# Stored expert outputs: the weighted add moves from GpSimd to VectorE with a second landing buffer, and the first scatter unit is peeled out of the dynamic loop

A Trainium2 kernel in raw Bass, reviewed for correctness before it was run.

## The reference

~~~python
import math
import jax, jax.numpy as jnp
from jax import lax
import numpy as np
D_MODEL = 1024
BATCH = 1
SEQ = 256
DEPTH = 2
N_MIXERS = 2
N_META = 16
Q_BLOCK = 128
SB_HEADS = 16
SB_HEAD_DIM = D_MODEL // SB_HEADS
DIFF_HEAD_DIM = 64
DIFF_HEADS = D_MODEL // (2 * DIFF_HEAD_DIM)
ROPE_THETA = 10000.0
D_FF = 2816
N_EXPERTS = 8
TOP_K = 2
D_FF_EXPERT = 3584
NORM_EPS = 1e-6
N_SB = (DEPTH + 1) // 2
N_DIFF = DEPTH // 2
N_DENSE = (DEPTH + 1) // 2
N_MOE = DEPTH // 2
kernel_name = "hybrid_stickbreaking_diffattn_moe"
def _rmsnorm(x, g):
    xf = x.astype(jnp.float32)
    y = xf * lax.rsqrt(jnp.mean(xf * xf, axis=-1, keepdims=True) + NORM_EPS)
    return (y * g.astype(jnp.float32)).astype(x.dtype)
def _sweep_query_blocks(block_fn, q):
    b, l = q.shape[0], q.shape[1]
    rest = q.shape[2:]
    n_blk = (l - N_META) // Q_BLOCK
    o_meta = block_fn(q[:, :N_META], jnp.arange(N_META, dtype=jnp.int32))
    q_real = jnp.moveaxis(q[:, N_META:].reshape((b, n_blk, Q_BLOCK) + rest), 1, 0)
    pos = N_META + jnp.arange(n_blk * Q_BLOCK, dtype=jnp.int32).reshape(n_blk, Q_BLOCK)
    o_real = lax.map(lambda a: block_fn(a[0], a[1]), (q_real, pos))
    o_real = jnp.moveaxis(o_real, 0, 1)
    o_real = o_real.reshape((b, n_blk * Q_BLOCK) + o_real.shape[3:])
    return jnp.concatenate([o_meta, o_real], axis=1)
def _stick_breaking_mixer(h, w_qkv, w_o):
    b, l, _ = h.shape
    q, k, v = jnp.split(h @ w_qkv, 3, axis=-1)
    q = q.reshape(b, l, SB_HEADS, SB_HEAD_DIM)
    k = k.reshape(b, l, SB_HEADS, SB_HEAD_DIM)
    v = v.reshape(b, l, SB_HEADS, SB_HEAD_DIM)
    scale = SB_HEAD_DIM ** -0.5
    k_pos = jnp.arange(l, dtype=jnp.int32)
    def block(qb, q_pos):
        z = jnp.einsum('bqhd,bkhd->bhqk', qb, k).astype(jnp.float32) * scale
        strict = k_pos[None, :] < q_pos[:, None]
        log_beta = jax.nn.log_sigmoid(z)
        log_keep = jnp.where(strict, jax.nn.log_sigmoid(-z), 0.0)
        log_keep_after = lax.cumsum(log_keep, axis=3, reverse=True) - log_keep
        a = jnp.where(strict, jnp.exp(log_beta + log_keep_after), 0.0)
        return jnp.einsum('bhqk,bkhd->bqhd', a.astype(v.dtype), v)
    o = _sweep_query_blocks(block, q)
    return o.reshape(b, l, D_MODEL) @ w_o
def _rope_tables(l):
    inv = ROPE_THETA ** (-jnp.arange(0, DIFF_HEAD_DIM, 2, dtype=jnp.float32) / DIFF_HEAD_DIM)
    ang = jnp.arange(l, dtype=jnp.float32)[:, None] * inv[None, :]
    return jnp.cos(ang), jnp.sin(ang)
def _apply_rope(x, cos, sin):
    c = cos[:, None, None, :]
    s = sin[:, None, None, :]
    xf = x.astype(jnp.float32)
    x1, x2 = jnp.split(xf, 2, axis=-1)
    return jnp.concatenate([x1 * c - x2 * s, x2 * c + x1 * s], axis=-1).astype(x.dtype)
def _diff_mixer(h, w_qkv, w_o, subln_g, lq1, lk1, lq2, lk2, lambda_init):
    b, l, _ = h.shape
    q, k, v = jnp.split(h @ w_qkv, 3, axis=-1)
    q = q.reshape(b, l, DIFF_HEADS, 2, DIFF_HEAD_DIM)
    k = k.reshape(b, l, DIFF_HEADS, 2, DIFF_HEAD_DIM)
    v = v.reshape(b, l, DIFF_HEADS, 2 * DIFF_HEAD_DIM)
    cos, sin = _rope_tables(l)
    q = _apply_rope(q, cos, sin)
    k = _apply_rope(k, cos, sin)
    lam = (jnp.exp(jnp.sum(lq1.astype(jnp.float32) * lk1.astype(jnp.float32)))
           - jnp.exp(jnp.sum(lq2.astype(jnp.float32) * lk2.astype(jnp.float32)))
           + lambda_init)
    scale = DIFF_HEAD_DIM ** -0.5
    k_pos = jnp.arange(l, dtype=jnp.int32)
    def block(qb, q_pos):
        s = jnp.einsum('bqhcd,bkhcd->bhcqk', qb, k).astype(jnp.float32) * scale
        causal = k_pos[None, :] <= q_pos[:, None]
        p = jax.nn.softmax(jnp.where(causal, s, -jnp.inf), axis=-1)
        w = p[:, :, 0] - lam * p[:, :, 1]
        return jnp.einsum('bhqk,bkhe->bqhe', w.astype(v.dtype), v)
    o = _sweep_query_blocks(block, q)
    o = _rmsnorm(o, subln_g) * (1.0 - lambda_init)
    return o.reshape(b, l, D_MODEL) @ w_o
def _swiglu(x, w_gate, w_up, w_down):
    return (jax.nn.silu(x @ w_gate) * (x @ w_up)) @ w_down
def _moe(h, w_router, w_gate, w_up, w_down):
    b, l, d = h.shape
    x = h.reshape(b * l, d)
    logits = (x @ w_router).astype(jnp.float32)
    top_v, top_i = lax.top_k(logits, TOP_K)
    gates = jax.nn.softmax(top_v, axis=-1)
    combine = jnp.sum(jax.nn.one_hot(top_i, N_EXPERTS, dtype=jnp.float32) * gates[..., None], axis=1)
    out = jnp.zeros_like(x)
    for e in range(N_EXPERTS):
        out = out + combine[:, e:e + 1].astype(x.dtype) * _swiglu(x, w_gate[e], w_up[e], w_down[e])
    return out.reshape(b, l, d)
def setup_inputs(seed: int = 0) -> dict:
    key = jax.random.key(seed)
    ks = jax.random.split(key, 20)
    f32 = jnp.float32
    def w(k, shape, fan_in):
        return jax.random.normal(k, shape, f32) * (fan_in ** -0.5)
    return {
        "x": jax.random.normal(ks[0], (BATCH, SEQ, D_MODEL), f32),
        "meta_tokens": jax.random.normal(ks[1], (N_META, D_MODEL), f32),
        "norm_gains": 1.0 + 0.05 * jax.random.normal(ks[2], (DEPTH, 2, D_MODEL), f32),
        "sb_w_qkv": w(ks[3], (N_SB, D_MODEL, 3 * D_MODEL), D_MODEL),
        "sb_w_o": w(ks[4], (N_SB, D_MODEL, D_MODEL), D_MODEL),
        "diff_w_qkv": w(ks[5], (N_DIFF, D_MODEL, 3 * D_MODEL), D_MODEL),
        "diff_w_o": w(ks[6], (N_DIFF, D_MODEL, D_MODEL), D_MODEL),
        "diff_subln": 1.0 + 0.05 * jax.random.normal(ks[7], (N_DIFF, 2 * DIFF_HEAD_DIM), f32),
        "diff_lambda_q1": 0.1 * jax.random.normal(ks[8], (N_DIFF, DIFF_HEAD_DIM), f32),
        "diff_lambda_k1": 0.1 * jax.random.normal(ks[9], (N_DIFF, DIFF_HEAD_DIM), f32),
        "diff_lambda_q2": 0.1 * jax.random.normal(ks[10], (N_DIFF, DIFF_HEAD_DIM), f32),
        "diff_lambda_k2": 0.1 * jax.random.normal(ks[11], (N_DIFF, DIFF_HEAD_DIM), f32),
        "ffn_w_gate": w(ks[12], (N_DENSE, D_MODEL, D_FF), D_MODEL),
        "ffn_w_up": w(ks[13], (N_DENSE, D_MODEL, D_FF), D_MODEL),
        "ffn_w_down": w(ks[14], (N_DENSE, D_FF, D_MODEL), D_FF),
        "moe_router": w(ks[15], (N_MOE, D_MODEL, N_EXPERTS), D_MODEL),
        "moe_w_gate": w(ks[16], (N_MOE, N_EXPERTS, D_MODEL, D_FF_EXPERT), D_MODEL),
        "moe_w_up": w(ks[17], (N_MOE, N_EXPERTS, D_MODEL, D_FF_EXPERT), D_MODEL),
        "moe_w_down": w(ks[18], (N_MOE, N_EXPERTS, D_FF_EXPERT, D_MODEL), D_FF_EXPERT),
        "final_norm": 1.0 + 0.05 * jax.random.normal(ks[19], (D_MODEL,), f32),
    }
def reference(x, meta_tokens, norm_gains, sb_w_qkv, sb_w_o, diff_w_qkv, diff_w_o, diff_subln,
              diff_lambda_q1, diff_lambda_k1, diff_lambda_q2, diff_lambda_k2,
              ffn_w_gate, ffn_w_up, ffn_w_down, moe_router, moe_w_gate, moe_w_up, moe_w_down,
              final_norm):
    b = x.shape[0]
    meta = jnp.broadcast_to(meta_tokens.astype(x.dtype)[None], (b, N_META, x.shape[-1]))
    h = jnp.concatenate([meta, x], axis=1)
    for i in range(DEPTH):
        j = i // N_MIXERS
        hn = _rmsnorm(h, norm_gains[i, 0])
        if i % N_MIXERS == 0:
            h = h + _stick_breaking_mixer(hn, sb_w_qkv[j], sb_w_o[j])
        else:
            lambda_init = 0.8 - 0.6 * math.exp(-0.3 * i)
            h = h + _diff_mixer(hn, diff_w_qkv[j], diff_w_o[j], diff_subln[j],
                                diff_lambda_q1[j], diff_lambda_k1[j],
                                diff_lambda_q2[j], diff_lambda_k2[j], lambda_init)
        hn = _rmsnorm(h, norm_gains[i, 1])
        if i % 2 == 0:
            h = h + _swiglu(hn, ffn_w_gate[j], ffn_w_up[j], ffn_w_down[j])
        else:
            h = h + _moe(hn, moe_router[j], moe_w_gate[j], moe_w_up[j], moe_w_down[j])
    h = _rmsnorm(h, final_norm)
    return h[:, N_META:]
_drawn_inputs = setup_inputs
def setup_inputs(seed=0):
    import zlib
    import numpy as np
    out = dict(_drawn_inputs(seed))
    spreads = {}
    factors = {'diff_lambda_k1': 8.0, 'diff_lambda_q2': 8.0}
    for name, (base, spread) in spreads.items():
        noise = np.random.default_rng([zlib.crc32(name.encode()), seed]).standard_normal(out[name].shape)
        drawn = base * np.exp(spread * noise) if base else spread * noise
        out[name] = __import__('jax').numpy.asarray(drawn.astype(out[name].dtype))
    for name, factor in factors.items():
        out[name] = (out[name] * factor).astype(out[name].dtype)
    return out
~~~

## The kernel before

This version passed the check below.

Parts that the change does not touch are left out, as marked.

~~~python
import math
from contextlib import ExitStack
import numpy as np
import concourse.bass as bass
from concourse import mybir
F32 = mybir.dt.float32
F32R = mybir.dt.float32r
I32 = mybir.dt.int32
ALU = mybir.AluOpType
ACT = mybir.ActivationFunctionType
AX_X = mybir.AxisListType.X
P = 128
D = 1024
KD = D // P
META = 16
SEQ = 256
L = META + SEQ
HD = 64
SB_HEADS = D // HD
DIFF_HEADS = D // (2 * HD)
FF = 2816
NF = FF // P
E = 8
FE = 3584
EPS = 1e-6
LAMBDA_INIT = 0.8 - 0.6 * math.exp(-0.3)
SCALE = HD ** -0.5
MASKED = -1e30
CHUNK = 4096
WIDE = CHUNK // KD
HALF = WIDE // P * P
QT = SEQ // P
BANK = 512
# ... lines 34 to 36 left out
KEY_TILES = (KT0, KT1, KT2)
SCW = KT1[1] + KT1[2]
DIAG = KT2[2] + P
PAIRS = SB_HEADS // 2
SCORES = (2, 4)
PV_BANK, VT_BANK = 6, 7
C_SB_QKV = 0
C_SB_O = PAIRS
C_UP = C_SB_O + 2
N_UP = -(-FF // WIDE)
C_DOWN = C_UP + 2 * N_UP
N_DOWN = -(-NF // 4)
C_D_QKV = C_DOWN + N_DOWN
C_D_O = C_D_QKV + DIFF_HEADS
C_MOE = C_D_O + 2
FC = FE // WIDE
CPU = 3 * FC
PIECES = 2 * CPU
PIECE = CHUNK // 2
RAW_SLOTS, SPLIT_SLOTS = 7, 3
MAX_UNITS = E + 3
STORED = E - 1
SUMS = (4, 7, 5, 6)
O_BANKS = (0, 1, 2, 3, VT_BANK, SCORES[1], SCORES[1] + 1, PV_BANK)
BACKS = (0, 1, 4, 3, 5, 6, 2, 0)
D_SCORES, DV_BANK, TURN_BANK, WT_BANK, DO_BANK = 2, 4, 5, 6, 7
D_O_BANKS = (0, 0, 1, 1, DV_BANK, DV_BANK, D_SCORES, D_SCORES)
SHORT = P + META
PLACES = SEQ + 2 * E
LOG_EXP = "natural_log_exp_and_others"
SILU = "silu_and_others"
SQRT = "sqrt_and_others"
# ... lines 69 to 98 left out
def build(nc, x, meta, gains, sb_qkv, sb_o, d_qkv, d_o, subln, lq1, lk1, lq2, lk2,
# ... lines 100 to 102 left out
    with ctx:
        def sb(name, shape, dt=F32, where=ctx):
            return where.enter_context(nc.sbuf_tensor(name, shape, dt))
        def sem(name):
            return ctx.enter_context(nc.semaphore(name))
        ps = ctx.enter_context(nc.psum_tensor("ps", [P, 8, BANK], F32))
# ... lines 109 to 125 left out
        xn3 = xn[:].rearrange("p (k t) -> p k t", t=L)
        flat = hT[:].rearrange("p k t -> p (k t)")
        slot_rows = xn[:, D:2 * D]
        token_slots = nc.dram_tensor("token_slots", (MAX_UNITS * P, D), F32)[:]
        output_slots = nc.dram_tensor("output_slots", ((STORED + 1) * P, D), F32)[:]
        nd = DIFF_HEADS * SEQ
        def phase(make):
            with ExitStack() as own:
                return make(own)
        def parts(own):
            return (sb("xh", [P, KD * L + P - META], F32R, where=own),
                    sb("xl", [P, KD * L + P - META], F32R, where=own))
        def layer0(own):
# ... lines 139 to 144 left out
            for name in ("soft", "att"):
                b[name] = sb(name, [P, 2, SCW], where=own)
            with ExitStack() as early:
                b["tokens"] = sb("tokens", [P, 3, D], where=early)
            for name in ("oh", "ol"):
# ... lines 150 to 166 left out
        def experts(own):
            b = {}
            for name, shape in (("tok", [P, QT, D]), ("sil", [P, BANK]), ("act", [P, BANK]), ("y", [P, D]),
                                ("pick", [P, QT, P])):
                b[name] = sb(name, shape, where=own)
            for name, width in (("payT", SEQ), ("gh", KD * P), ("gl", KD * P), ("eah", 2 * BANK), ("eal", 2 * BANK)):
                b[name] = sb(name, [P, width], F32R, where=own)
            for name, shape in (("acc", [P, QT, D]), ("rank", [P, 2, QT, E, E]), ("lgT", [E, SEQ]), ("r", [P, 10, QT, E]),
                                ("one", [P, 8, QT]), ("pos", [P, QT, 12]), ("gate", [P, QT, 12]),
                                ("over", [P, 20, E]), ("unit_f", [P, 16]), ("place", [P, 10, E]), ("row_f", [P, 8])):
                b[name] = sb(name, shape, where=own)
            b["unit_i"] = sb("unit_i", [1, 16], I32, where=own)
            b["row_i"] = sb("row_i", [P, 8], I32, where=own)
            return b
        xh, xl = phase(parts)
        sq3, raw_more = phase(lambda own: (sb("sq3", [P, 4 * BANK], where=own), sb("raw_more", [P, PIECE], where=own)))
        sb("overlay", [P, 2 * (KD * L + P - META)])
        b0, bf, b1, bm = phase(layer0), phase(feed_forward), phase(layer1), phase(experts)
        tokens_in, vec_rows = b0["tokens"], b0["vec_rows"]
        neg_from, neg_ones, ident_r = (b0["stick"][:, i * P:(i + 1) * P] for i in range(3))
        strict = b0["stick"][:, 3 * P:3 * P + DIAG]
        probs = xn[:].rearrange("p (a j t) -> p a j t", a=2, j=4)
        causal, cos, sin = (b1["con"][:, i * L:(i + 1) * L] for i in range(3))
        soft_row = b0["soft"][:].rearrange("p a b -> p (a b)")
        raw_landed = [sem(f"raw_landed{i}") for i in range(3)]
        piece_landed = [sem(f"piece_landed{i}") for i in range(RAW_SLOTS)]
        wh_ready, wl_ready = sem("wh_ready"), sem("wl_ready")
        wh_used, w_used = sem("wh_used"), sem("w_used")
        base_in, stick_in = sem("base_in"), sem("stick_in")
# ... lines 196 to 224 left out
        counted, lgT_ev, logit_turned, tok_scaled = sem("counted"), sem("lgT_ev"), sem("logit_turned"), sem("tok_scaled")
        pick_ready, gathered, gh_ready, gl_ready = sem("pick_ready"), sem("gathered"), sem("gh_ready"), sem("gl_ready")
        esil_ready, eprod_ready = sem("esil_ready"), sem("eprod_ready")
        eT_done, eah_ready, eal_ready = sem("eT_done"), sem("eah_ready"), sem("eal_ready")
        payT_done, payT_ev = sem("payT_done"), sem("payT_ev")
        half_done, y_low = sem("half_done"), sem("y_low")
        y_ev, sc_done, acc_done = sem("y_ev"), sem("sc_done"), sem("acc_done")
        fin_sq, fin_root, fin_ready = sem("fin_sq"), sem("fin_root"), sem("fin_ready")
        fin_part, fin_gained, fin_scaled = sem("fin_part"), sem("fin_gained"), sem("fin_scaled")
        pool_step, zero_rows = sem("pool_step"), sem("zero_rows")
        spread_in, slots_in, slots_used = sem("spread_in"), sem("slots_in"), sem("slots_used")
        gates_ready, y_stored, y_free = sem("gates_ready"), sem("y_stored"), sem("y_free")
        fetched, pooled = sem("fetched"), sem("pooled")
        def cols(w, i):
            return w[:, WIDE * i:min(WIDE * (i + 1), w.shape[1])].rearrange("(k p) n -> p k n", p=P)
        def rows(w, i):
            return w[WIDE * i:min(WIDE * (i + 1), w.shape[0]), :].rearrange("(k p) n -> p k n", p=P)
        by_pair = sb_qkv[0].rearrange("(k p) (s g n) -> g s p k n", p=P, s=3, n=P)
        by_head = d_qkv[0].rearrange("(k p) (s g n) -> g s p k n", p=P, s=3, n=P)
        sources = [by_pair[i] for i in range(PAIRS)] + [cols(sb_o[0], i) for i in range(2)]
        for i in range(N_UP):
            sources += [cols(ffn_gate[0], i), cols(ffn_up[0], i)]
        sources += [rows(ffn_down[0], i) for i in range(N_DOWN)]
        sources += [by_head[i] for i in range(DIFF_HEADS)] + [cols(d_o[0], i) for i in range(2)]
        assert len(sources) == C_MOE
# ... lines 250 to 252 left out
        unit_chunks = [("g", 0), ("u", 0)]
        for i in range(1, FC):
            unit_chunks += [("g", i), ("u", i), ("d", i - 1)]
        unit_chunks += [("d", FC - 1)]
        at = {c: j for j, c in enumerate(unit_chunks)}
        def raw_piece(p):
# ... lines 259 to 262 left out
        def half_of(parts_, i):
            return parts_[:, i % 2 * BANK:(i % 2 + 1) * BANK]
        def split_piece(w, p):
            slot = p % SPLIT_SLOTS
# ... lines 267 to 282 left out
        def _(sp):
# ... lines 284 to 289 left out
            for c, src in enumerate(sources):
# ... lines 291 to 293 left out
                if c in by_three:
                    dst = dst.rearrange("p (k s n) -> p k s n", s=3, n=P)
                    for part_ in range(3):
                        sp.dma_start(dst[:, :, part_], src[part_]).then_inc(raw_landed[c % 3], 16)
                else:
                    dst = dst.rearrange("p (k n) -> p k n", n=src.shape[2])
# ... lines 300 to 331 left out
        def _(pool):
# ... lines 333 to 335 left out
            pool.wait_ge(w_used, 4)
            for u in range(1, STORED + 1):
                pool.dma_start(token_slots[u * P:(u + 1) * P, :], c_zero).then_inc(zero_rows, 16)
            pool.dma_start(output_slots[STORED * P:(STORED + 1) * P, :], c_zero).then_inc(zero_rows, 16)
            pool.wait_ge(w_used, C_D_QKV)
            pool.dma_start(b1["con"][:], c_diff).then_inc(diff_in, 16)
            pool.wait_ge(logit_done, 1)
            pool.wait_ge(back_done, 8)
            pool.dma_start(xn[:, 0:D], final_norm[None, :].to_broadcast([P, D])).then_inc(gain_in, 16)
            steps = [0]
            def step(ins):
# ... lines 347 to 357 left out
            for t in range(QT):
                step(pool.tensor_scalar(place[:, 2 + t], bm["pos"][:, t, 0:E], P + 0.5, None, ALU.is_gt))
                step(pool.tensor_tensor(place[:, 2 + t], place[:, 2 + t], there, ALU.mult))
                step(pool.tensor_tensor(place[:, 2 + t], place[:, 2 + t], bm["pos"][:, t, 0:E], ALU.add))
                step(pool.tensor_tensor(place[:, 2 + t], place[:, 2 + t], here, ALU.add))
                for choice in range(2):
                    step(pool.tensor_tensor(place[:, 4 + 2 * t + choice], place[:, 2 + t], r[:, 2 if choice == 0 else 5, t],
                                            ALU.mult))
            for half in (4, 2):
                step(pool.tensor_tensor(place[:, 4:8, 0:half], place[:, 4:8, 0:half], place[:, 4:8, half:2 * half], ALU.add))
            step(pool.tensor_tensor(row_f[:, 0:4], place[:, 4:8, 0], place[:, 4:8, 1], ALU.add))
            step(pool.tensor_scalar(row_f[:, 4:8], row_f[:, 0:4], float(STORED * P), None, ALU.min))
            step(pool.tensor_copy(row_i[:], row_f[:]))
            def token_row(c):
                return bass.IndirectOffsetOnAxis(ap=row_i[:, c:c + 1], axis=0)
            pool.wait_ge(zero_rows, 16 * (STORED + 1))
            pool.wait_ge(tok_scaled, 2 * QT)
            for t in range(QT):
                for choice in range(2):
                    pool.indirect_dma_start(token_slots, token_row(2 * t + choice), bm["tok"][:, t, :], None).then_inc(spread_in, 16)
            pool.wait_ge(spread_in, 64)
            pool.nop().then_inc(y_free, 1)
            for u in range(1, STORED + 1):
                if u >= 2:
                    pool.wait_ge(slots_used, u - 1)
                pool.dma_start(slot_rows, token_slots[u * P:(u + 1) * P, :]).then_inc(slots_in, 16)
                pool.wait_ge(y_ev, 2 * u + 2)
                pool.dma_start(output_slots[(u - 1) * P:u * P, :], bm["y"][:]).then_inc(y_stored, 16)
                pool.wait_ge(y_stored, 16 * u)
                pool.nop().then_inc(y_free, 1 if u < STORED else 1 + MAX_UNITS)
            pool.wait_ge(gates_ready, 1)
            pool.wait_ge(acc_ev, 4)
            for t in range(QT):
                for choice in range(2):
                    pool.indirect_dma_start(flat[:, choice * D:(choice + 1) * D], None, output_slots,
                                            token_row(4 + 2 * t + choice)).then_inc(fetched, 16)
                pool.wait_ge(fetched, 32 * (t + 1))
                for choice in range(2):
                    part_ = flat[:, choice * D:(choice + 1) * D]
                    step(pool.tensor_scalar(part_, part_, bm["one"][:, 6 + choice, t:t + 1], None, ALU.mult))
                    step(pool.tensor_tensor(bm["acc"][:, t, :], bm["acc"][:, t, :], part_, ALU.add))
            pool.nop().then_inc(pooled, 1)
        @block.scalar
        def _(act):
            def split_high(c):
                act.wait_ge(raw_landed[c % 3], landed(c))
                if c >= 2:
                    act.wait_ge(wh_used, c - 1)
                    act.wait_ge(wl_ready, c - 1)
                n = size[c]
                act.copy(wh[:, c % 2, 0:n], raw[:, c % 3, 0:n]).then_inc(wh_ready, 1)
            def split_high_half(c, half):
                if half == 0:
                    act.wait_ge(raw_landed[c % 3], landed(c))
# ... lines 412 to 622 left out
            act.wait_ge(gap_ready, 1)
            act.activation(bm["one"][:, 5, :], bm["one"][:, 4, :], ACT.Exp).then_inc(gap_exp, 1)
            act.preload_act_table_set(SILU)
            gathered_high(1)
            unit_split(0, 2)
            def output_out(u):
                act.wait_ge(w_used, u * PIECES + C_MOE)
                act.wait_ge(y_free, u)
                for h in range(2):
                    act.copy(bm["y"][:, h * BANK:(h + 1) * BANK], ps[:, 2 + h, :]).then_inc(y_ev, 1)
            act.nop().then_inc(y_ev, 2)
            act.nop().then_inc(payT_ev, STORED)
            def scale_tokens(n):
                act.wait_ge(rsT_scaled, 1)
                part_ = bm["tok"][:, n % 2, n // 2 * BANK:(n // 2 + 1) * BANK]
                act.mul(part_, part_, rsT[:, n % 2:n % 2 + 1]).then_inc(tok_scaled, 1)
            def unit_body(u, scatter, first=False):
                def turned_high(i):
                    act.wait_ge(eT_done, u * FC + i + 1)
                    act.copy(half_of(bm["eah"], i), ps[:, 4, :]).then_inc(eah_ready, 1)
                for j, (kind, i) in enumerate(unit_chunks):
                    if 2 * j + 3 < PIECES:
                        unit_split(u, 2 * j + 3)
                    if kind == "d" and i + 1 < FC:
                        turned_high(i + 1)
                    if 2 * j + 4 < PIECES:
                        unit_split(u, 2 * j + 4)
                    if (kind, i) == ("g", 1):
                        turned_high(0)
                    if kind == "g":
                        act.wait_ge(w_used, u * PIECES + C_MOE + 2 * j + 2)
                        if i:
                            act.wait_ge(eprod_ready, u * FC + i)
                        act.activation(bm["sil"][:], ps[:, 0, :], ACT.Silu).then_inc(esil_ready, 1)
                    if kind == "d" and i + 1 < FC:
                        if scatter and i + 1 == 3:
                            act.wait_ge(payT_done, u + 1)
                            act.copy(bm["payT"][:], ps[:, 7, 0:SEQ]).then_inc(payT_ev, 1)
                        if not scatter and i + 1 == FC - 1:
                            gathered_high(u + 2)
                    if first and j < 2:
                        scale_tokens(2 * j)
                        scale_tokens(2 * j + 1)
            unit_body(0, False, first=True)
            with act.Fori(1, STORED) as u:
                unit_split(u, 0)
                unit_split(u, 1)
                output_out(u)
                unit_split(u, 2)
                unit_body(u, False)
            unit_split(STORED, 0)
            unit_split(STORED, 1)
            output_out(STORED)
            unit_split(STORED, 2)
            def last_outputs(n):
                act.wait_ge(half_done, n)
                act.copy(bm["gh"][:, 0:BANK], ps[:, 2, :]).then_inc(y_ev, 1)
                act.wait_ge(w_used, n * PIECES + C_MOE)
                act.wait_ge(y_free, n)
                act.copy(bm["y"][:, BANK:2 * BANK], ps[:, 3, :]).then_inc(y_ev, 1)
            act.wait_ge(routed, 1)
            units = act.value_load(bm["unit_i"][0:1, 15:16], min_val=E, max_val=MAX_UNITS)
            with act.Fori(STORED, units) as u:
                with act.If(u > STORED):
                    last_outputs(u)
                    unit_split(u, 0)
                    unit_split(u, 1)
                    unit_split(u, 2)
                    gathered_high(u + 1)
                unit_body(u, True)
            act.preload_act_table_set(SQRT)
            last_outputs(units)
            def square_out(half, t):
                act.wait_ge(acc_done, units * 4 + 2 * half + t + 1)
                spare = bm["tok"][:, 0, t * BANK:(t + 1) * BANK] if half == 0 else bm[("sil", "act")[t]][:]
                act.activation(spare, bm["acc"][:, t, half * BANK:(half + 1) * BANK], ACT.Square,
                               accum_out=small[:, 4 + 2 * half + t:5 + 2 * half + t]).then_inc(fin_sq, 1)
            def root_out(t):
                act.wait_ge(fin_sq, 3 + t)
                act.wait_ge(fin_part, 1)
                act.activation(small[:, 10 + t:11 + t], small[:, 6 + t:7 + t], ACT.Sqrt, bias=small[:, 8 + t:9 + t],
                               scale=1.0 / D).then_inc(fin_root, 1)
# ... lines 705 to 711 left out
            act.wait_ge(fin_rec, 2)
            act.mul(bm["tok"][:, 1, 0:BANK], bm["tok"][:, 1, 0:BANK], small[:, 13:14]).then_inc(fin_scaled, 1)
        @block.vector
        def _(dve):
# ... lines 716 to 750 left out
            step(dve.memset(vec_rows[:], 0.0))
            dve.nop().then_inc(rows_zero, 1)
            dve.memset(eps[:], EPS).then_inc(pads, 1)
            dve.memset(b0["k"][:, :, L:], 0.0).then_inc(pads, 1)
# ... lines 755 to 765 left out
            step(dve.tensor_tensor(small[:, 1:2], vecs[:, 35:36], vecs[:, 36:37], ALU.mult))
            dve.tensor_scalar(gsub[:], vecs[:, 32:33], 1.0 - LAMBDA_INIT, None, ALU.mult).then_inc(lam_sum_in, 1)
            sum_squares(0)
            polish(0)
# ... lines 770 to 916 left out
            def head_max(n):
# ... lines 918 to 927 left out
                dve.wait_ge(ds_free, 2 * n + 2)
                dve.tensor_scalar(st[:, 4:8], st[:, 0:4], -1.0, None, ALU.mult).then_inc(max_ready, 1)
            def head_mix(n):
                st = b1["stat"][:, n % 2, :]
                dve.wait_ge(probs_ready, 4 * n + 4)
                step(dve.reciprocal(st[:, 8:12], st[:, 8:12]))
                dve.tensor_scalar(st[:, 12:14], st[:, 9:12:2], neg_lam[:, 0:1], None, ALU.mult).then_inc(part_ready, 1)
                for t in range(2):
                    w = SHORT if t == 0 else L
# ... lines 937 to 962 left out
            def save_tokens(n):
                dve.wait_ge(back_done, n + 1)
                if n >= 2:
                    dve.wait_ge(tok_squared, n + 1)
                dve.tensor_copy(bm["acc"][:, n % 2, n // 2 * BANK:(n // 2 + 1) * BANK], ps[:, BACKS[n], :]).then_inc(acc_ev, 1)
            for n in range(0, KD, 2):
                c = C_D_O + n // 4
# ... lines 970 to 997 left out
            step(dve.tensor_reduce(rank, higher, AX_X, ALU.add))
            dve.tensor_scalar(sel, rank, 1.5, None, ALU.is_lt).then_inc(sel_ready, 1)
            dve.wait_ge(rooted, 4)
            step(dve.tensor_tensor(small[:, 18:20], small[:, 14:16], small[:, 16:18], ALU.mult))
# ... lines 1002 to 1010 left out
            posp = bm["pos"][:, :, 0:E]
            def pick(u):
                for t in range(QT):
                    ins = dve.tensor_scalar(bm["pick"][:, t, :], slots, bm["pos"][:, t, bass.ds(u, 1)], None, ALU.is_equal)
# ... lines 1015 to 1027 left out
            def gathered_low(k, halves=(0, 1)):
                for h in halves:
                    s = slice(h * BANK, (h + 1) * BANK)
                    dve.wait_ge(gh_ready, k * 2 + h - 1)
                    dve.tensor_tensor(bm["gl"][:, s], ps[:, 5 + h, :], raw_f(bm["gh"][:, s]), ALU.subtract).then_inc(gl_ready, 1)
# ... lines 1033 to 1036 left out
            def count_units():
                dve.memset(unit_f[:], 0.0)
                dve.tensor_scalar(posm, posp, float(P), None, ALU.subtract)
                for j in range(MAX_UNITS - E):
                    ins = dve.tensor_scalar(over[:, 2 + j], over[:, 1], float(j + 1), None, ALU.is_equal)
                step(ins)
                step(dve.tensor_reduce(unit_f[:, 15:16], more, AX_X, ALU.add))
                step(dve.tensor_scalar(unit_f[:, 15:16], unit_f[:, 15:16], float(E), None, ALU.add))
            def list_units():
                for j in range(MAX_UNITS - E):
# ... lines 1047 to 1053 left out
            def share():
                dve.wait_ge(gap_exp, 1)
                step(dve.tensor_scalar(g1, eg, 1.0, None, ALU.add))
                step(dve.reciprocal(g1, g1))
                step(dve.tensor_tensor(g2, eg, g1, ALU.mult))
                for t in range(QT):
                    ins = dve.tensor_scalar(gat[:, t], top1[:, t], g1[:, t:t + 1], None, ALU.mult)
                step(ins)
            def list_gates():
# ... lines 1063 to 1066 left out
                for j in range(MAX_UNITS - E):
                    for t in range(QT):
                        ins = dve.tensor_tensor_reduce(over[:, 7 + 5 * j + 2 * t], over[:, 2 + j], bm["gate"][:, t, 0:E],
                                                       1.0, 0.0, ALU.mult, ALU.add, bm["gate"][:, t, E + j:E + j + 1])
                step(ins)
                dve.nop().then_inc(gates_ready, 1)
            dve.nop().then_inc(pick_ready, STORED - 1)
            dve.nop().then_inc(y_low, STORED)
            dve.nop().then_inc(acc_done, 4 * E)
            def last_outputs(k):
                dve.wait_ge(y_ev, k * 2 + 1)
                dve.tensor_tensor(bm["gl"][:, 0:BANK], ps[:, 2, :], raw_f(bm["gh"][:, 0:BANK]), ALU.subtract).then_inc(y_low, 1)
                dve.wait_ge(pooled, 1)
                for n in range(4):
                    t = n % 2
                    dve.wait_ge(sc_done, k * 4 + n + 1)
                    a = bm["acc"][:, t, n // 2 * BANK:(n // 2 + 1) * BANK]
                    dve.scalar_tensor_tensor(out=a, in0=ps[:, SUMS[n], :], scalar=bm["gate"][:, t, bass.ds(k - 1, 1)], in1=a,
                                             op0=ALU.mult, op1=ALU.add).then_inc(acc_done, 1)
            def unit_body(u, scatter, first=False):
                def turned_low(i):
                    dve.wait_ge(eah_ready, u * FC + i + 1)
                    dve.tensor_tensor(half_of(bm["eal"], i), ps[:, 4, :], raw_f(half_of(bm["eah"], i)),
                                      ALU.subtract).then_inc(eal_ready, 1)
                for j, (kind, i) in enumerate(unit_chunks):
                    if 2 * j + 3 < PIECES:
                        unit_split(u, 2 * j + 3)
                    if kind == "u":
                        dve.wait_ge(esil_ready, u * FC + i + 1)
                        dve.wait_ge(w_used, u * PIECES + C_MOE + 2 * j + 2)
                        if i:
                            dve.wait_ge(eT_done, u * FC + i)
                        dve.tensor_tensor(bm["act"][:], bm["sil"][:], ps[:, 1, :], ALU.mult).then_inc(eprod_ready, 1)
                    if (kind, i) == ("g", 1):
                        turned_low(0)
                    if kind == "d" and i + 1 < FC:
                        turned_low(i + 1)
                    if 2 * j + 4 < PIECES:
                        unit_split(u, 2 * j + 4)
                    if not scatter and kind == "d" and i + 1 == FC - 1:
                        gathered_low(u + 2)
                    if first and j < 2:
                        save_tokens(2 + j)
                    if first and j == 2:
                        count_units()
                    if first and j == 4:
                        list_units()
                    if first and j == 6:
                        share()
                    if first and j == 8:
                        list_gates()
            unit_body(0, False, first=True)
            with dve.Fori(1, STORED) as u:
                for p in range(SPLIT_SLOTS):
                    unit_split(u, p)
                unit_body(u, False)
            for p in range(SPLIT_SLOTS):
                unit_split(STORED, p)
            dve.wait_ge(routed, 1)
            units = dve.value_load(bm["unit_i"][0:1, 15:16], min_val=E, max_val=MAX_UNITS)
            with dve.Fori(STORED, units) as u:
                dve.wait_ge(payT_done, u)
                pick(u)
                with dve.If(u > STORED):
                    last_outputs(u)
                    for p in range(SPLIT_SLOTS):
                        unit_split(u, p)
                    gathered_low(u + 1)
                unit_body(u, True)
            last_outputs(units)
            def finish_out(t, half):
                s = slice(half * BANK, (half + 1) * BANK)
                dve.scalar_tensor_tensor(out=bm["tok"][:, t, s], in0=bm["acc"][:, t, s], scalar=small[:, 12 + t:13 + t],
                                         in1=xn[:, s], op0=ALU.mult, op1=ALU.mult).then_inc(fin_ready, 1)
            dve.wait_ge(fin_sq, 2)
            dve.tensor_scalar(small[:, 8:10], small[:, 4:6], 1.0 / D, EPS, ALU.mult, ALU.add).then_inc(fin_part, 1)
            dve.wait_ge(gain_in, 16)
            dve.tensor_tensor(bm["tok"][:, 1, 0:BANK], bm["acc"][:, 1, 0:BANK], xn[:, 0:BANK], ALU.mult).then_inc(fin_gained, 1)
            dve.wait_ge(fin_root, 1)
            dve.reciprocal(small[:, 12:13], small[:, 10:11]).then_inc(fin_rec, 1)
            dve.wait_ge(fin_rec, 1)
# ... lines 1148 to 1154 left out
        def _(pe):
            def chunk_products(c, tiles, k_tiles, ncols, outp, highs, lows, tile_free, last_done,
                               await_k=None, after_high=None, first=True, last=True):
                high, low = wh[:, c % 2, :], wl[:, c % 2, :]
                pe.wait_ge(wh_ready, c + 1)
# ... lines 1160 to 1340 left out
            for i in range(N_UP):
                for kind in range(2):
                    c = C_UP + 2 * i + kind
                    def tile_free(m):
                        f = 4 * i + m
                        if f >= 4:
                            pe.wait_ge(prod_ready if kind else g_free, f - 3)
                        elif kind == 0:
                            pe.wait_ge(residual, 5 + f)
# ... lines 1350 to 1354 left out
                    chunk_products(c, up_tiles(i), KD, up_tiles(i) * P, lambda m: ps[:, 4 * kind + m, 0:L],
                                   part(xh, slice(0, L), L), part(xl, slice(0, L), L), tile_free,
                                   u_done if kind else g_done, await_k=gained_parts(1) if c == C_UP else None,
                                   after_high=after_high)
            for i in range(N_DOWN - 1):
# ... lines 1360 to 1364 left out
                chunk_products(C_DOWN + i, KD, up_tiles(i), D, lambda m: ps[:, m, 0:L],
                               lambda k: bf["ah"][:, 4 * i + k, :], lambda k: bf["al"][:, 4 * i + k, :], tile_free,
                               None, await_k=split_k, first=(i == 0), last=False)
            c = C_DOWN + N_DOWN - 1
            high, low = wh[:, c % 2, :], wl[:, c % 2, :]
# ... lines 1370 to 1576 left out
            def turn_slots(u, half):
# ... lines 1578 to 1581 left out
                if half:
                    pe.nop().then_inc(slots_used, 1)
            pe.nop().then_inc(sc_done, 4 * E)
            pe.nop().then_inc(payT_done, STORED)
            pe.nop().then_inc(half_done, STORED)
            def unit_body(u, scatter, first=False):
                gh, gl = bm["gh"], bm["gl"]
                def up(i, kind):
                    bank = 0 if kind == "g" else 1
                    if i:
                        pe.wait_ge(esil_ready if kind == "g" else eprod_ready, u * FC + i)
                    for p in (2 * at[kind, i], 2 * at[kind, i] + 1):
                        high, low, k0 = split_piece(wh, p), split_piece(wl, p), p % 2 * (KD // 2)
# ... lines 1595 to 1608 left out
                def down(i, pieces):
                    ah, al = half_of(bm["eah"], i), half_of(bm["eal"], i)
                    pe.wait_ge(eal_ready, u * FC + i + 1)
                    if i == 0:
                        pe.wait_ge(y_ev, u * 2 + 2)
# ... lines 1614 to 1631 left out
                def last_down(half):
                    ah, al = half_of(bm["eah"], FC - 1), half_of(bm["eal"], FC - 1)
                    pe.wait_ge(eal_ready, u * FC + FC)
                    for p in (2 * at["d", FC - 1], 2 * at["d", FC - 1] + 1):
                        high, low, k0 = split_piece(wh, p), split_piece(wl, p), p % 2 * 2
# ... lines 1637 to 1645 left out
                        for k in range(2):
                            s = slice((k0 + k) * P, (k0 + k + 1) * P)
                            w = low[:, k * D + half * BANK:k * D + (half + 1) * BANK]
                            ins = pe.matmul(ps[:, 2 + half, :], ah[:, s], w, start=False, stop=(k0 + k == 3))
                        if half:
# ... lines 1651 to 1653 left out
                def turn(i):
                    pe.wait_ge(eprod_ready, u * FC + i + 1)
                    if i:
                        pe.wait_ge(eal_ready, u * FC + i)
                    elif scatter:
                        pe.wait_ge(acc_done, u * 4 + 1)
                    elif first:
# ... lines 1661 to 1664 left out
                    ins.then_inc(eT_done, 1)
                for i in range(FC):
                    up(i, "g")
                    if i == 1:
                        turn(0)
                    up(i, "u")
                    if i >= 1:
                        down(i - 1, (0,))
                        turn(i)
                        down(i - 1, (1,))
                    if scatter and i == 3:
                        pe.wait_ge(pick_ready, u + 1)
                        pe.wait_ge(acc_done, u * 4 + 4)
                        for t in range(QT):
                            ins = pe.transpose(ps[:, 7, t * P:(t + 1) * P], bm["pick"][:, t, :], ident)
                        ins.then_inc(payT_done, 1)
                if not scatter:
                    turn_slots(u + 1, 0)
                    turn_slots(u + 1, 1)
                    down(FC - 1, (0, 1))
                    return
                last_down(0)
# ... lines 1687 to 1691 left out
                for t in range(QT):
                    to = payT[:, t * P:(t + 1) * P]
                    pe.matmul(ps[:, SUMS[t], :], to, gh[:, 0:BANK], start=True, stop=False)
                    pe.matmul(ps[:, SUMS[t], :], to, gl[:, 0:BANK], start=False, stop=True).then_inc(sc_done, 1)
                pe.wait_ge(y_ev, u * 2 + 4)
                for t in range(QT):
                    pe.matmul(ps[:, SUMS[2 + t], :], raw_f(payT[:, t * P:(t + 1) * P]), bm["y"][:, BANK:2 * BANK],
                              start=True, stop=True).then_inc(sc_done, 1)
            unit_body(0, False, first=True)
            with pe.Fori(1, STORED) as u:
                unit_body(u, False)
            pe.wait_ge(routed, 1)
            units = pe.value_load(bm["unit_i"][0:1, 15:16], min_val=E, max_val=MAX_UNITS)
            with pe.Fori(STORED, units) as u:
                with pe.If(u > STORED):
                    pe.wait_ge(tok_scaled, 2 * QT)
                    pe.wait_ge(acc_done, u * 4 + 4)
                    gather(u, 0)
                    gather(u, 1)
                unit_body(u, True)
_INS = ["x", "meta_tokens", "norm_gains", "sb_w_qkv", "sb_w_o", "diff_w_qkv", "diff_w_o", "diff_subln",
        "diff_lambda_q1", "diff_lambda_k1", "diff_lambda_q2", "diff_lambda_k2", "ffn_w_gate", "ffn_w_up",
        "ffn_w_down", "moe_router", "moe_w_gate", "moe_w_up", "moe_w_down", "final_norm"]
def by_piece(name, w):
    if name in ("moe_w_gate", "moe_w_up"):
        w = w.reshape(E, 2, KD // 2, P, FC, WIDE).transpose(0, 4, 1, 3, 2, 5)
    elif name == "moe_w_down":
        w = w.reshape(E, FC, 2, WIDE // P // 2, P, D).transpose(0, 1, 2, 4, 3, 5)
    elif name == "diff_w_qkv":
        turned = w[:, :, 0:2 * D].reshape(-1, D, 2 * D // HD, 2, 2, 16).transpose(0, 1, 2, 4, 3, 5)
        return np.concatenate([turned.reshape(-1, D, 2 * D), w[:, :, 2 * D:]], 2)
    else:
        return w
    return w.reshape(E * FC * 2 * P, PIECE)
def kernel(**inputs):
    import concourse.bacc as bacc
    from concourse.bass_utils import run_bass_kernel_spmd
    nc = bacc.Bacc("TRN2", target_bir_lowering=False, num_devices=1)
    arrays, args = {}, []
    for name, a in [(n, inputs[n]) for n in _INS] + list(constants().items()):
        a = np.ascontiguousarray(by_piece(name, a))
        arrays[f"in_{name}"] = a
        args.append(nc.dram_tensor(f"in_{name}", a.shape, mybir.dt.from_np(a.dtype), kind="ExternalInput").ap())
    args.append(nc.dram_tensor("out", (1, SEQ, D), F32, kind="ExternalOutput").ap())
# ... lines 1736 to 1739 left out
~~~

## The change

The change takes the gate-weighted accumulation of the seven stored units off the Pool queue. Pool now only gathers rows, into `flat` for the first token tile and `sq3` for the second, and VectorE adds them in eight fused `scalar_tensor_tensor` steps spread through unit 7. Unit 7 becomes straight-line code on ACT, DVE and PE, and the dynamic loop covers only overflow units under `If(units > E)`. The last low-part turn of a scatter unit also moves ahead of the final weight split, so PE receives its operand sooner.

~~~diff
--- before.py
+++ after.py
@@ -179,8 +179,9 @@
             b["row_i"] = sb("row_i", [P, 8], I32, where=own)
             return b
         xh, xl = phase(parts)
         sq3, raw_more = phase(lambda own: (sb("sq3", [P, 4 * BANK], where=own), sb("raw_more", [P, PIECE], where=own)))
+        outputs_of = (flat, sq3[:])
         sb("overlay", [P, 2 * (KD * L + P - META)])
         b0, bf, b1, bm = phase(layer0), phase(feed_forward), phase(layer1), phase(experts)
         tokens_in, vec_rows = b0["tokens"], b0["vec_rows"]
         neg_from, neg_ones, ident_r = (b0["stick"][:, i * P:(i + 1) * P] for i in range(3))
@@ -233,9 +234,9 @@
         fin_part, fin_gained, fin_scaled = sem("fin_part"), sem("fin_gained"), sem("fin_scaled")
         pool_step, zero_rows = sem("pool_step"), sem("zero_rows")
         spread_in, slots_in, slots_used = sem("spread_in"), sem("slots_in"), sem("slots_used")
         gates_ready, y_stored, y_free = sem("gates_ready"), sem("y_stored"), sem("y_free")
-        fetched, pooled = sem("fetched"), sem("pooled")
+        fetched, stored_added = sem("fetched"), sem("stored_added")
         def cols(w, i):
             return w[:, WIDE * i:min(WIDE * (i + 1), w.shape[1])].rearrange("(k p) n -> p k n", p=P)
         def rows(w, i):
             return w[WIDE * i:min(WIDE * (i + 1), w.shape[0]), :].rearrange("(k p) n -> p k n", p=P)
@@ -384,20 +385,13 @@
                 pool.wait_ge(y_ev, 2 * u + 2)
                 pool.dma_start(output_slots[(u - 1) * P:u * P, :], bm["y"][:]).then_inc(y_stored, 16)
                 pool.wait_ge(y_stored, 16 * u)
                 pool.nop().then_inc(y_free, 1 if u < STORED else 1 + MAX_UNITS)
-            pool.wait_ge(gates_ready, 1)
             pool.wait_ge(acc_ev, 4)
             for t in range(QT):
                 for choice in range(2):
-                    pool.indirect_dma_start(flat[:, choice * D:(choice + 1) * D], None, output_slots,
+                    pool.indirect_dma_start(outputs_of[t][:, choice * D:(choice + 1) * D], None, output_slots,
                                             token_row(4 + 2 * t + choice)).then_inc(fetched, 16)
-                pool.wait_ge(fetched, 32 * (t + 1))
-                for choice in range(2):
-                    part_ = flat[:, choice * D:(choice + 1) * D]
-                    step(pool.tensor_scalar(part_, part_, bm["one"][:, 6 + choice, t:t + 1], None, ALU.mult))
-                    step(pool.tensor_tensor(bm["acc"][:, t, :], bm["acc"][:, t, :], part_, ALU.add))
-            pool.nop().then_inc(pooled, 1)
         @block.scalar
         def _(act):
             def split_high(c):
                 act.wait_ge(raw_landed[c % 3], landed(c))
@@ -681,16 +675,17 @@
                 act.wait_ge(y_free, n)
                 act.copy(bm["y"][:, BANK:2 * BANK], ps[:, 3, :]).then_inc(y_ev, 1)
             act.wait_ge(routed, 1)
             units = act.value_load(bm["unit_i"][0:1, 15:16], min_val=E, max_val=MAX_UNITS)
-            with act.Fori(STORED, units) as u:
-                with act.If(u > STORED):
+            unit_body(STORED, True)
+            with act.If(units > E):
+                with act.Fori(E, units) as u:
                     last_outputs(u)
                     unit_split(u, 0)
                     unit_split(u, 1)
                     unit_split(u, 2)
                     gathered_high(u + 1)
-                unit_body(u, True)
+                    unit_body(u, True)
             act.preload_act_table_set(SQRT)
             last_outputs(units)
             def square_out(half, t):
                 act.wait_ge(acc_done, units * 4 + 2 * half + t + 1)
@@ -1075,21 +1070,33 @@
             dve.nop().then_inc(acc_done, 4 * E)
             def last_outputs(k):
                 dve.wait_ge(y_ev, k * 2 + 1)
                 dve.tensor_tensor(bm["gl"][:, 0:BANK], ps[:, 2, :], raw_f(bm["gh"][:, 0:BANK]), ALU.subtract).then_inc(y_low, 1)
-                dve.wait_ge(pooled, 1)
+                dve.wait_ge(stored_added, 8)
                 for n in range(4):
                     t = n % 2
                     dve.wait_ge(sc_done, k * 4 + n + 1)
                     a = bm["acc"][:, t, n // 2 * BANK:(n // 2 + 1) * BANK]
                     dve.scalar_tensor_tensor(out=a, in0=ps[:, SUMS[n], :], scalar=bm["gate"][:, t, bass.ds(k - 1, 1)], in1=a,
                                              op0=ALU.mult, op1=ALU.add).then_inc(acc_done, 1)
-            def unit_body(u, scatter, first=False):
+            def add_stored(n):
+                t, half, choice = n // 4, n % 4 // 2, n % 2
+                dve.wait_ge(fetched, 32 * (t + 1))
+                if n:
+                    dve.wait_ge(stored_added, n)
+                a = bm["acc"][:, t, half * BANK:(half + 1) * BANK]
+                got = outputs_of[t][:, choice * D + half * BANK:choice * D + (half + 1) * BANK]
+                dve.scalar_tensor_tensor(out=a, in0=got, scalar=one[:, 6 + choice, t:t + 1], in1=a, op0=ALU.mult,
+                                         op1=ALU.add).then_inc(stored_added, 1)
+            def unit_body(u, scatter, first=False, stored=False):
                 def turned_low(i):
                     dve.wait_ge(eah_ready, u * FC + i + 1)
                     dve.tensor_tensor(half_of(bm["eal"], i), ps[:, 4, :], raw_f(half_of(bm["eah"], i)),
                                       ALU.subtract).then_inc(eal_ready, 1)
                 for j, (kind, i) in enumerate(unit_chunks):
+                    at_end = scatter and kind == "d" and i + 1 == FC - 1
+                    if at_end:
+                        turned_low(i + 1)
                     if 2 * j + 3 < PIECES:
                         unit_split(u, 2 * j + 3)
                     if kind == "u":
                         dve.wait_ge(esil_ready, u * FC + i + 1)
@@ -1098,12 +1105,14 @@
                             dve.wait_ge(eT_done, u * FC + i)
                         dve.tensor_tensor(bm["act"][:], bm["sil"][:], ps[:, 1, :], ALU.mult).then_inc(eprod_ready, 1)
                     if (kind, i) == ("g", 1):
                         turned_low(0)
-                    if kind == "d" and i + 1 < FC:
+                    if kind == "d" and i + 1 < FC and not at_end:
                         turned_low(i + 1)
                     if 2 * j + 4 < PIECES:
                         unit_split(u, 2 * j + 4)
+                    if stored and 8 <= j < 16:
+                        add_stored(j - 8)
                     if not scatter and kind == "d" and i + 1 == FC - 1:
                         gathered_low(u + 2)
                     if first and j < 2:
                         save_tokens(2 + j)
@@ -1123,17 +1132,20 @@
             for p in range(SPLIT_SLOTS):
                 unit_split(STORED, p)
             dve.wait_ge(routed, 1)
             units = dve.value_load(bm["unit_i"][0:1, 15:16], min_val=E, max_val=MAX_UNITS)
-            with dve.Fori(STORED, units) as u:
-                dve.wait_ge(payT_done, u)
-                pick(u)
-                with dve.If(u > STORED):
+            dve.wait_ge(payT_done, STORED)
+            pick(STORED)
+            unit_body(STORED, True, stored=True)
+            with dve.If(units > E):
+                with dve.Fori(E, units) as u:
+                    dve.wait_ge(payT_done, u)
+                    pick(u)
                     last_outputs(u)
                     for p in range(SPLIT_SLOTS):
                         unit_split(u, p)
                     gathered_low(u + 1)
-                unit_body(u, True)
+                    unit_body(u, True)
             last_outputs(units)
             def finish_out(t, half):
                 s = slice(half * BANK, (half + 1) * BANK)
                 dve.scalar_tensor_tensor(out=bm["tok"][:, t, s], in0=bm["acc"][:, t, s], scalar=small[:, 12 + t:13 + t],
@@ -1701,15 +1713,16 @@
             with pe.Fori(1, STORED) as u:
                 unit_body(u, False)
             pe.wait_ge(routed, 1)
             units = pe.value_load(bm["unit_i"][0:1, 15:16], min_val=E, max_val=MAX_UNITS)
-            with pe.Fori(STORED, units) as u:
-                with pe.If(u > STORED):
+            unit_body(STORED, True)
+            with pe.If(units > E):
+                with pe.Fori(E, units) as u:
                     pe.wait_ge(tok_scaled, 2 * QT)
                     pe.wait_ge(acc_done, u * 4 + 4)
                     gather(u, 0)
                     gather(u, 1)
-                unit_body(u, True)
+                    unit_body(u, True)
 _INS = ["x", "meta_tokens", "norm_gains", "sb_w_qkv", "sb_w_o", "diff_w_qkv", "diff_w_o", "diff_subln",
         "diff_lambda_q1", "diff_lambda_k1", "diff_lambda_q2", "diff_lambda_k2", "ffn_w_gate", "ffn_w_up",
         "ffn_w_down", "moe_router", "moe_w_gate", "moe_w_up", "moe_w_down", "final_norm"]
 def by_piece(name, w):
~~~

## The check

The check is the build for the chip, then a run in the instruction-level simulator with its race detector on. The run must end, and the outputs must be finite and agree with the reference within bounds. The ways it can end:

A. it passes
B. a data race: two accesses to the same memory (SBUF, PSUM or DRAM) that nothing orders, a PSUM bank conflict among them
C. a semaphore race: a wait that different increments can meet, or an increment or clear that is not ordered with a wait and can change what the wait sees
D. deadlock or hang: instructions wait on each other for ever, whether the build finds the cycle, the simulator stops, or the run times out
E. NaN or inf turns up in an output or on the way
F. wrong values: finite, but they differ from the reference by more than the check allows
G. a read of memory that was never written or still holds another tile's data, or an access out of bounds
H. the build refuses the kernel: no space, an operand or instruction that the hardware rules do not allow, or a check of the builder such as low-precision accumulation
I. the chip stops the program with an error

## The review, before the run

**Gather semaphore `fetched` (least trusted).**
- Before, Pool issued the two gathers of tile 0 and ran `pool.wait_ge(fetched, 32 * (t + 1))` before issuing those of tile 1. At most 32 increments were therefore outstanding at the wait for 32.
- Now four `indirect_dma_start(...).then_inc(fetched, 16)` go out with no wait between them, for a total of 64. DVE waits `fetched, 32` for n = 0..3 and `fetched, 64` for n = 4..7.
- The wait for 64 is sound because it needs everything. The wait for 32 is not, because all four transfers may be in flight.
- The Trainium skill's "DMA: Bandwidth & Descriptors" page says each of 16 engines posts its own +1. It also says a later DMA on a shared semaphore can fill an earlier one's count. For example, 14 + 10 + 5 + 3 = 32 with neither tile-0 gather complete.
- Nothing else orders tile 1's increments after DVE's first wait. `acc_ev` and `y_stored` come before all four gathers, and Pool does not wait on `stored_added`.
- Elsewhere the kernel uses `raw_landed` per slot and `piece_landed` per slot. The visible group waits (`zero_rows`, `spread_in`) ask for the whole total.
- One semaphore per tile, or a Pool wait between the tiles, would close this.
- The only escape is a detector that treats gathers on one Pool queue as completing in order.

**Landing buffers.**
- `flat` is 8*272 = 2176 floats and `sq3` is 2048, so two 1024-wide slices fit in each.
- `sq3` and `raw_more` sit inside the reserved overlay (2*2288 floats) and are disjoint, so piece loads into `raw_more` do not touch `sq3`.
- Earlier uses of `sq3` lie before the MoE units. Pool reaches the gathers only after `y_ev` 16 and `acc_ev` 4, and the fourth `acc_ev` follows `tok_squared` 4.

**Accumulator.**
- `save_tokens` raises `acc_ev`. Pool waits for 4 before gathering, so `fetched` carries that order to DVE.
- The eight adds chain with `dve.wait_ge(stored_added, n)`. `last_outputs` waits for 8 before touching `acc`.
- Pool no longer writes `acc`.

**Gates.** `g1` and `g2` are written with `step` on DVE in unit 0. DVE now reads them itself, so dropping Pool's `gates_ready` wait loses nothing. The bare name `one` must be bound in the hidden DVE lines; neighbouring names such as `over` and `unit_f` are used the same way.

**Deadlock through the adds.**
- DVE blocks on `fetched` at j = 8 of unit 7. Pool needs `y_ev` >= 16, which is the initial 2 plus two from each of output_out(1..7).
- ACT runs `output_out(STORED)` before `unit_body(STORED, True)`. It depends on PE finishing unit 6 and on `y_free` 7, which is 1 + 6. There is no cycle.

**Reordered turn.**
- FC = 7 and there are 21 chunks and 42 pieces. `at_end` holds at j = 19, where the only remaining split is piece 41.
- `turned_low(6)` needs PE's `turn(6)`, which follows piece 38. Low part 38 was split at j = 17.
- ACT's high split of 41 needs slot 38 free, not DVE's low split of 41. There is no cycle.

**Peeled loop.**
- Unit 7 runs once on ACT, DVE and PE with the former bodies. Units 8 and up keep their prelude.
- With `units == E` all three skip the loop, and `last_outputs(units)` finds the same counts as before.
- `acc_done` starts at 32, which satisfies unit 7's wait for 29 and, at i == 3, its wait for 32.

**Numerics.** The multiply-then-add order per choice is unchanged, all in F32.

Chances: A 20%, B 11%, C 59%, D 4%, E 1%, F 2%, G 1%, H 2%, I 0%.
Forecast: C

## The result

The version failed with a semaphore race.

~~~text
SemaphoreRace: DVE (I-4439) waits for semaphore $236 fetched >= 32, which can be met by Pool (I-924) (incremented it to 16), Pool (I-927) (incremented it to 32) and also by Pool (I-930) (incremented it to 48), Pool (I-933) (incremented it to 64): on hardware the wait may pass after either.
~~~

## The repair

A later version passed the same check. Against the failing version:

~~~diff
--- before.py
+++ after.py
@@ -1074,19 +1074,19 @@
                 dve.wait_ge(stored_added, 8)
                 for n in range(4):
                     t = n % 2
                     dve.wait_ge(sc_done, k * 4 + n + 1)
                     a = bm["acc"][:, t, n // 2 * BANK:(n // 2 + 1) * BANK]
                     dve.scalar_tensor_tensor(out=a, in0=ps[:, SUMS[n], :], scalar=bm["gate"][:, t, bass.ds(k - 1, 1)], in1=a,
                                              op0=ALU.mult, op1=ALU.add).then_inc(acc_done, 1)
             def add_stored(n):
                 t, half, choice = n // 4, n % 4 // 2, n % 2
-                dve.wait_ge(fetched, 32 * (t + 1))
+                dve.wait_ge(fetched, 32 * QT)
                 if n:
                     dve.wait_ge(stored_added, n)
                 a = bm["acc"][:, t, half * BANK:(half + 1) * BANK]
                 got = outputs_of[t][:, choice * D + half * BANK:choice * D + (half + 1) * BANK]
                 dve.scalar_tensor_tensor(out=a, in0=got, scalar=one[:, 6 + choice, t:t + 1], in1=a, op0=ALU.mult,
                                          op1=ALU.add).then_inc(stored_added, 1)
             def unit_body(u, scatter, first=False, stored=False):
                 def turned_low(i):
                     dve.wait_ge(eah_ready, u * FC + i + 1)
~~~

## Why

The four gathers of stored expert outputs all increment one semaphore, `fetched`, by 16 each. The order in Pool's code is tile 0 choice 0, tile 0 choice 1, tile 1 choice 0, tile 1 choice 1, so the issue-order totals are 16, 32, 48 and 64. The tool's message lists the same four steps for Pool instructions I-924, I-927, I-930 and I-933.

In the version before, the loop over `t` held `pool.wait_ge(fetched, 32 * (t + 1))` between the two tiles. Pool did not issue the gathers of tile 1 until the count was 32. At that moment only two gathers had been issued, so 32 could only mean that both were complete.

The change deletes that line from Pool and writes the same expression on VectorE, in `add_stored`: `dve.wait_ge(fetched, 32 * (t + 1))`. The threshold is the same, but the wait no longer holds back the next issue. Pool now issues all four gathers in a row, and nothing in its code waits for VectorE in between.

For `n` from 0 to 3, `t` is 0 and the wait is for 32 out of a possible 64. The increments of tile 1 can supply part of that 32 while a gather of tile 0 is still landing. The intended meaning, that tile 0 is in `flat`, does not follow from the count. The message says this: the wait "can be met by" I-924 and I-927 "and also by" I-930 and I-933.

The waits for `n` from 4 to 7 ask for 64, the whole total, and are sound. The message names one instruction, I-4439. The line is reached four times with a wait for 32, and the evidence does not say which of the four it is, though the cause is the same for each.

The repair changes one line, to `dve.wait_ge(fetched, 32 * QT)`. With `QT` equal to 2 this is 64 for every `n`. Only 64 increments are ever made in the gather loop, so the wait passes only when all four gathers have landed. This cures the fault and does not merely quiet the checker.

It adds no cycle: the wait for 32 already needed Pool to reach the gathers, and Pool issues all four with no wait between them. The price is that the adds of tile 0 also wait for the gathers of tile 1. One semaphore per tile would keep the two tiles apart; no run of that form is shown.

The repair shown touches nothing else. The second landing buffer `outputs_of`, the peeled unit 7, the `If(units > E)` guard, the earlier `turned_low`, the `stored_added` chain and the dropped `gates_ready` wait all remain in the version that passed. None of them caused this failure. Whether the checked run entered the overflow loop is not shown.

## On a chip

The fault could do harm on a chip: VectorE could read rows of `flat` that have not landed and add stale data into `acc`. The Trainium skill's "DMA: Bandwidth & Descriptors" page supports this, since it describes 16 separate completion increments per DMA and stale reads seen on trn2 when two DMAs in flight shared a semaphore. No run shown here measured wrong values for these indirect gathers.

## The review in hindsight

The forecast was right and named the place. The deciding step was to compare how many gathers could be outstanding at the wait before and after the move: "At most 32 increments were therefore outstanding at the wait for 32" against four transfers in flight with a total of 64. It then checked that nothing else held back the gathers of tile 1: "Pool does not wait on `stored_added`." It also separated the sound wait for 64 from the unsound one for 32, and that difference is exactly what the repair uses.

One small overreach stands beside it. "Earlier uses of `sq3` lie before the MoE units" is stated as checked, but the lines that would show every use of `sq3` are among those left out. The repaired version passed with `sq3` as a landing buffer, so the claim did no harm.

## What to carry to other kernels

When a wait on a DMA semaphore moves from the issuing engine to the consumer, it no longer by itself limits how many transfers are in flight, even if its threshold is unchanged. Count all the increments that may have been issued on the semaphore by the time of each wait: unless the later transfers were issued only after a wait for the counted ones, a threshold below that total does not say which transfers are done. Wait for the whole total, or give each group its own semaphore and wait for that group's whole total.
